# A change to a kernel

A Trainium2 kernel in raw Bass. Each change is traced through the code before it is run; then its result is given, and at the end why.

## The inputs

From the reference program:

~~~python
D_MODEL = 1024
BATCH = 1
SEQ = 256
DEPTH = 2
N_EVEN = (DEPTH + 1) // 2
N_ODD = DEPTH // 2
DN_ALPHA = (2.0 * DEPTH) ** 0.25
DN_BETA = (8.0 * DEPTH) ** -0.25
LN_EPS = 1e-5
NEG = -1e30
Q_BLOCK = 128
GM_WIDTH = D_MODEL // 2
GM_GROUPS = 4
GM_GROUP_DIM = GM_WIDTH // GM_GROUPS
GM_CHUNK = 128
MLA_HEADS = 8
MLA_NOPE = 64
MLA_ROPE = 32
MLA_V = 64
MLA_Q_RANK = D_MODEL // 4
MLA_KV_RANK = D_MODEL // 8
ROPE_BASE = 10000.0
AB_IN = 2 * GM_WIDTH + MLA_Q_RANK + MLA_KV_RANK + MLA_ROPE
AB_MIX = GM_WIDTH + MLA_HEADS * MLA_V
AB_SPLITS = (GM_WIDTH, 2 * GM_WIDTH, 2 * GM_WIDTH + MLA_Q_RANK,
             2 * GM_WIDTH + MLA_Q_RANK + MLA_KV_RANK)
NSA_HEADS = 16
NSA_GROUPS = 2
NSA_HPG = NSA_HEADS // NSA_GROUPS
NSA_DH = 64
NSA_CMP_LEN = 32
NSA_CMP_STRIDE = 16
NSA_CMP_HIDDEN = 256
NSA_SEL_LEN = 64
NSA_TOPK = 8
NSA_SEL_QBLOCK = 64
NSA_WINDOW = 512
NSA_BRANCHES = 3
NSA_KV = NSA_GROUPS * NSA_DH
C_MIX = NSA_HEADS * NSA_DH
NSA_FORCE = 1e4
MOE_GROUPS = 4
def setup_inputs(seed=0):
    out = dict(first_inputs(seed))
    for name, value in second_inputs(seed + 1).items():
        if name != "x":
            out[name + "_2"] = value
    return out
def setup_inputs(seed=0):
    import zlib
    import numpy as np
    out = dict(_drawn_inputs(seed))
    spreads = {}
    factors = {'ab_gm_ln_g': 2.713,
     'ab_gm_ln_b': 5.992,
     'ab_mla_q_norm': 4.85,
     'ab_mla_kv_norm': 3.336,
     'c_cmp_pos': 3.599,
     'c_gate_b': 4.971,
     'moe_b_rg': 4.641,
     'moe_b_re': 6.495,
     'q_gain_2': 8.0,
     'k_gain_2': 8.0,
     'conv_b_2': 3.816,
     'ln_g_2': 4.524,
     'ln_b_2': 5.206,
     'beta_attn_2': 5.353,
     'beta_conv_2': 5.39,
     'final_g_2': 2.839}
    for name, (base, spread) in spreads.items():
        noise = np.random.default_rng([zlib.crc32(name.encode()), seed]).standard_normal(out[name].shape)
        drawn = base * np.exp(spread * noise) if base else spread * noise
        out[name] = __import__('jax').numpy.asarray(drawn.astype(out[name].dtype))
    for name, factor in factors.items():
        out[name] = (out[name] * factor).astype(out[name].dtype)
    return out
~~~

## The kernel

This version passes the check below. Parts that the changes do not touch are left out, as marked.

~~~python
import math
from contextlib import ExitStack
import numpy as np
import concourse.bass as bass
from concourse import mybir
F32 = mybir.dt.float32
F32R = mybir.dt.float32r
BF16 = mybir.dt.bfloat16
U32 = mybir.dt.uint32
I32 = mybir.dt.int32
ALU = mybir.AluOpType
ACT = mybir.ActivationFunctionType
AX_X = mybir.AxisListType.X
P = 128
SEQ = 256
NT = SEQ // P
D = 1024
KD = D // P
CHUNK = 256
BANK = 512
UNIT = 1024
LOWEST = -3.0e38
NEG = -1e30
LN_EPS = 1e-5
RMS_EPS = 1e-6
DEPTH = 2
ALPHA = (2.0 * DEPTH) ** 0.25
GM_W, GM_G = 512, 4
Q_RANK, KV_RANK, ROPE = 256, 128, 32
MLA_H, NOPE, MLA_V = 8, 64, 64
MLA_D = NOPE + ROPE
NSA_H, NSA_G, DH = 16, 2, 64
CMP_LEN, CMP_STRIDE, CMP_HID = 32, 16, 256
N_CMP = SEQ // CMP_STRIDE - CMP_LEN // CMP_STRIDE + 1
MOE_G, MOE_E, MOE_HID = 4, 8, 256
N_EXP = MOE_G * MOE_E
Q_HEADS, KV_HEADS = 8, 2
QW, KVW, CONV_W, CONV_K = 512, 128, 512, 31
PEER_H, PEER_K, PEER_TOP = 8, 128, 16
STOP = None
class Program:
    def __init__(self, nc, ctx):
        self.nc, self.ctx = nc, ctx
        self.engine = {"tensor": nc.tensor, "vector": nc.vector, "scalar": nc.scalar,
                       "gpsimd": nc.gpsimd, "sync": nc.sync}
        self.done = {e: ctx.enter_context(nc.semaphore(f"{e}_done")) for e in self.engine}
        self.count = {e: 0 for e in self.engine}
        self.passed = {e: {} for e in self.engine}
    def wait(self, engine, tokens):
        for sem, value in tokens:
            if value > self.passed[engine].get(sem.name, 0):
                self.passed[engine][sem.name] = value
                self.engine[engine].wait_ge(sem, value)
    def op(self, engine, issue, *after):
        if engine != "tensor" and self.count[engine]:
            after += ((self.done[engine], self.count[engine]),)
        self.wait(engine, after)
        self.count[engine] += 1
        issue(self.engine[engine]).then_inc(self.done[engine], 1)
        return (self.done[engine], self.count[engine])
    def quiet(self, engine, issue, *after):
        self.wait(engine, after)
        issue(self.engine[engine])
    def dma(self, queue, dst, src, sem):
        self.engine[queue].dma_start(dst, src).then_inc(sem, 16)
    def latest(self, engine):
        return (self.done[engine], self.count[engine])
    def stage(self):
        tokens = [t for t in map(self.latest, ("tensor", "vector", "scalar", "gpsimd")) if t[1]]
        for e in ("tensor", "vector", "scalar", "gpsimd"):
            self.wait(e, tokens)
class Ring:
    def __init__(self, prog, name, queue, slots, width):
        self.prog, self.queue, self.n = prog, queue, slots
        self.buf = [prog.ctx.enter_context(prog.nc.sbuf_tensor(f"{name}{i}", [P, width], F32))
                    for i in range(slots)]
        self.sem = [prog.ctx.enter_context(prog.nc.semaphore(f"{name}_filled{i}"))
                    for i in range(slots)]
        self.fills = [0] * slots
        self.free = [()] * slots
        self.at = 0
    def load(self, *moves):
        s = self.at % self.n
        self.at += 1
        assert self.free[s] is not None, "the slot is in use"
        self.prog.wait(self.queue, self.free[s])
        self.free[s] = None
        for source, place in moves:
            self.fills[s] += 16
            self.prog.dma(self.queue, place(self.buf[s]), source, self.sem[s])
        return s, self.buf[s], (self.sem[s], self.fills[s])
    def release(self, s, *tokens):
        self.free[s] = tokens
def build(nc, A, out):
    with ExitStack() as ctx:
        _build(nc, ctx, A, out)
def _build(nc, ctx, A, out):
    p = Program(nc, ctx)
    def sb(name, shape, dt=F32):
        return ctx.enter_context(nc.sbuf_tensor(name, shape, dt))
    def PE(f, *after):
        return p.op("tensor", f, *after)
    def V(f, *after):
        return p.op("vector", f, *after)
    def S(f, *after):
        return p.op("scalar", f, *after)
    def G(f, *after):
        return p.op("gpsimd", f, *after)
    psum = [ctx.enter_context(nc.psum_tensor(f"bank{i}", [P, BANK], F32)) for i in range(8)]
    bank_free = [() for _ in range(8)]
    weights = Ring(p, "weight", "sync", 5, UNIT)
    vectors = Ring(p, "vector_param", "gpsimd", 2, D)
    def pair(name, shape):
        return sb(name + "_hi", shape, F32R)[:], sb(name + "_lo", shape, F32R)[:]
    SPLITS = 5
    splits = [pair(f"split{i}", [P, UNIT]) for i in range(SPLITS)]
    split_free = [() for _ in range(SPLITS)]
# ... lines 118 to 123 left out
    ones = sb("ones", [P, P])
    iota = sb("iota", [P, P])
    causal = sb("causal", [P, NT, SEQ])
    ARENA = 21376
    arena = sb("arena", [P, ARENA])
    top = [0]
    def fresh():
        p.stage()
        top[0] = 0
    def room(shape, parts=P, dt=F32):
        n = int(np.prod(shape))
        a = arena[0:parts, top[0]:top[0] + n]
        top[0] += n
        assert top[0] <= ARENA, top[0]
        if dt is BF16:
            a = a[:, 0:n // 2]
            top[0] -= n // 2
        if dt is not F32:
            a = a.bitcast(dt)
        if len(shape) == 2:
            a = a.rearrange("p (a b) -> p a b", a=shape[0])
        elif len(shape) == 3:
            a = a.rearrange("p (a b c) -> p a b c", a=shape[0], b=shape[1])
        elif len(shape) == 4:
            a = a.rearrange("p (a b c d) -> p a b c d", a=shape[0], b=shape[1], c=shape[2])
        return a
    def constant(name, tile):
        s = ctx.enter_context(nc.semaphore(f"{name}_loaded"))
        p.dma("scalar", tile, A[name], s)
        return (s, 16)
    t_ident = constant("c_ident", ident[:])
    t_iota = constant("c_iota", iota[:])
    t_causal = constant("c_causal", causal[:])
    t_ones = V(lambda e: e.memset(ones[:], 1.0))
    t_x = constant("x", x_rows[:])
    t_ctx = constant("ctx_2", ctx_rows[:])
    def bcast(ap, shape):
        return ap.broadcast_to(shape)
    def product(bank_ap, pairs, *after):
        for i, (lhsT, rhs, *tok) in enumerate(pairs):
            last = i == len(pairs) - 1
            f = lambda e, l=lhsT, r=rhs, a=(i == 0), z=last: e.matmul(bank_ap, l, r, start=a, stop=z)
            if last:
                return PE(f, *after, *tok)
            p.quiet("tensor", f, *after, *tok)
    def product3(bank_ap, pairs, *after):
        return product(bank_ap, [x for (l, r, *tok) in pairs for x in
                                 ((l[0], r[0], *tok), (l[0], r[1]), (l[1], r[0]))], *after)
    def at(parts, *index):
        return parts[0][index], parts[1][index]
    def split(parts, src, *after, engine=V):
        tok = S(lambda e: e.activation(parts[0], src, ACT.Copy), *after)
        return engine(lambda e: e.tensor_tensor(parts[1], src, parts[0].bitcast(F32), ALU.subtract), tok)
    announced, landed, ready = [], [], []
    def announce(*units):
        announced.extend(units)
    def shaped(buf, shape):
        n = int(np.prod(shape))
        return buf[:, 0:n] if len(shape) == 1 else buf[:, 0:n].rearrange("p (a b) -> p a b", a=shape[0])
    def feed():
        moved = True
        while moved:
            moved = False
# ... lines 187 to 191 left out
            if landed and split_free[i] is not None:
# ... lines 193 to 199 left out
                moved = True
    def take(shape, fed=True):
        if fed:
            feed()
        unit = ready.pop(0)
        assert list(unit[0][0].shape[1:]) == list(shape), (unit[0][0].shape, shape)
        return unit
    evac_turn = [0]
    def copy_out(dst, src, *after):
        evac_turn[0] += 1
        if evac_turn[0] % 2:
            return S(lambda e: e.activation(dst, src, ACT.Copy), *after)
        return V(lambda e: e.tensor_copy(dst, src), *after)
    def to_cols(dst, rows, n, banks, *after, evac=None):
        tokens = []
# ... lines 215 to 232 left out
    HK = KD // 2
    def announce_chunks(w, *chunks):
        for c0, cn in chunks:
            announce(*[(w[i * HK * P:(i + 1) * HK * P, c0:c0 + cn].rearrange("(k p) n -> p k n", p=P), (HK, cn))
                       for i in range(2)])
    def take_chunk(cn):
        units = [take((HK, cn)) for _ in range(2)]
        return (lambda k, cols: at(units[k // HK][0], slice(None), k % HK, cols),
                [u[1] for u in units], [u[2] for u in units])
    def release_splits(numbers, *tokens):
        for i in numbers:
            split_free[i] = tokens
    def project_rows(cols, cn, bank, *after):
        wt, numbers, tok = take_chunk(cn)
        for t in range(NT):
            o = psum[bank][:, t * CHUNK:t * CHUNK + cn]
            done = product3(o, [(at(cols, slice(None), k, slice(t * P, (t + 1) * P)), wt(k, slice(0, cn)))
                                for k in range(KD)], *after, *tok, *bank_free[bank])
        release_splits(numbers, done)
        return psum[bank][:].rearrange("p (t n) -> p t n", t=NT)[:, :, 0:cn], done
    def project_cols(cols, bank, *after):
        wt, numbers, tok = take_chunk(CHUNK)
        for j in range(2):
            o = psum[bank][:, j * SEQ:(j + 1) * SEQ]
            done = product3(o, [(wt(k, slice(j * P, (j + 1) * P)), at(cols, slice(None), k)) for k in range(KD)],
                            *after, *tok, *bank_free[bank])
        release_splits(numbers, done)
        return psum[bank][:].rearrange("p (j t) -> p j t", j=2), done
    def vector_row(*sources):
        at, moves = 0, []
        for v in sources:
            n = v.shape[0]
            moves.append((v.partition_broadcast(P), lambda b, a=at, n=n: b[:, a:a + n]))
            at += n
        return vectors.load(*moves)
    small = sb("small", [P, 128])
    small_at = [0]
    def tiny(n):
        if small_at[0] + n > 128:
            small_at[0] = 0
        a = small[:, small_at[0]:small_at[0] + n]
        small_at[0] += n
        return a
    def inv_root(dst, src, eps, *after):
        tok = V(lambda e: e.tensor_scalar(dst, src, eps, None, ALU.add), *after)
        tok = S(lambda e: e.activation(dst, dst, ACT.Sqrt), tok)
        return V(lambda e: e.reciprocal(dst, dst), tok)
    def normalise(dst, src, width, *after):
        n = -(-width // 512)
        w = width // n
        stats, mv, rstd = tiny(6 * n), tiny(2), tiny(1)
        for i in range(n):
            tok = V(lambda e, i=i: e.bn_stats(stats[:, 6 * i:6 * i + 6], src[:, w * i:w * (i + 1)]),
                    *after)
        tok = V(lambda e: e.bn_aggr(mv, stats), tok)
        tok = inv_root(rstd, mv[:, 1:2], LN_EPS, tok)
        return V(lambda e: e.tensor_scalar(dst, src, mv[:, 0:1], rstd, ALU.subtract, ALU.mult), tok)
    def rms_factor(src, width, scratch, eps, *after):
        ms, r = tiny(1), tiny(1)
        tok = V(lambda e: e.tensor_tensor_reduce(scratch, src, src, 1.0 / width, 0.0, ALU.mult,
                                                 ALU.add, ms), *after)
        return r, inv_root(r, ms, eps, tok)
    def affine_rows(rows, g, b, scratch_tok):
        sg, bg, tg = vector_row(g)
        sb_, bb, tb = vector_row(b)
        toks = []
        for t in range(NT):
            a = V(lambda e, t=t: e.tensor_tensor(rows[:, t, :], rows[:, t, :], bg[:, 0:g.shape[0]], ALU.mult),
                  scratch_tok[t], tg)
            toks.append(V(lambda e, t=t: e.tensor_tensor(rows[:, t, :], rows[:, t, :], bb[:, 0:g.shape[0]],
                                                         ALU.add), a, tb))
        vectors.release(sg, toks[-1])
        vectors.release(sb_, toks[-1])
        return toks
    def post_norm(g, b, residual_toks):
        toks = [normalise(x_rows[:, t, :], x_rows[:, t, :], D, residual_toks[t]) for t in range(NT)]
        return affine_rows(x_rows, g, b, toks)
    def add_scaled_residual(c0, cn, ps, done):
        return [V(lambda e, t=t: e.scalar_tensor_tensor(
            out=x_rows[:, t, c0:c0 + cn], in0=x_rows[:, t, c0:c0 + cn], scalar=ALPHA,
            in1=ps[:, t, :], op0=ALU.mult, op1=ALU.add), done) for t in range(NT)]
    def attention(tile, heads, nk, q_of, k_of, v_of, scale, mask, finish, bufs, *after):
        masked, prob, prob_t, neg_max, sums = bufs
        hg = BANK // nk
# ... lines 317 to 352 left out
        def flips(g):
            b = 2 + g % 2
            for i in range(4):
                tok = PE(lambda e, i=i: e.transpose(psum[b][:, i * P:(i + 1) * P],
                                                    prob[g % 3][:, i * P:(i + 1) * P], ident[:]),
                         *exp_tok[g], *bank_free[b])
            prob_free[g] = (tok,)
            tok = copy_out(prob_t[g % 3], psum[b][:], tok, *pt_free.get(g - 3, ()))
            bank_free[b] = (tok,)
            t_tok[g] = tok
        def values(g):
            for i in range(hg):
                h = order[g * hg + i]
                b = 4 + (h // 8) % 2
                o = psum[b][:, (h % 8) * DH:(h % 8 + 1) * DH]
                tok = product(o, [(prob_t[g % 3][:, (i * kt + j) * P:(i * kt + j + 1) * P], v_of(h, j))
                                  for j in range(kt)], t_tok[g], *bank_free[b])
                if (g * hg + i) % 8 == 7:
                    h -= h % 8
                    bank_free[b] = finish(h, psum[b][:].rearrange("p (h d) -> p h d", h=8),
                                          sums[:, h:h + 8], tok)
            pt_free[g] = (tok,)
# ... lines 375 to 381 left out
    def attention_buffers():
        return ([room([BANK]) for _ in range(2)], [room([BANK]) for _ in range(3)],
                [room([BANK]) for _ in range(3)], room([NSA_H]), room([NSA_H]))
    def mixer_0():
# ... lines 386 to 391 left out
        toks = {}
# ... lines 393 to 395 left out
        for j, (_, cn, dst, first) in enumerate(parts_of_h):
# ... lines 397 to 409 left out
        s_pos = ctx.enter_context(nc.semaphore("positions_loaded"))
        p.wait("scalar", [p.latest("vector")])
        p.dma("scalar", pos_i, A["positions"], s_pos)
        p.dma("scalar", freq, A["c_freq"], s_pos)
        tok = V(lambda e: e.tensor_copy(pos, pos_i), (s_pos, 32))
        tok = V(lambda e: e.tensor_tensor(ang, bcast(pos.unsqueeze(2), [P, NT, half]),
                                          bcast(freq.unsqueeze(1), [P, NT, half]), ALU.mult), tok)
        tok = V(lambda e: e.tensor_scalar(turns, ang, 1.0 / (2 * math.pi), None, ALU.mult), tok)
        magic = 1.5 * 2.0 ** 23
        tok = V(lambda e: e.tensor_scalar(turns, turns, magic, None, ALU.add), tok)
        tok = V(lambda e: e.tensor_scalar(turns, turns, magic, None, ALU.subtract), tok)
# ... lines 421 to 450 left out
        QD = MLA_H * MLA_D
# ... lines 452 to 477 left out
        tok = None
# ... lines 479 to 492 left out
        for j, (dst, src) in enumerate(((qc, q_rows), (kc, k_rows))):
# ... lines 494 to 529 left out
            def finish(h0, ps, sums, tok, t=t):
                tok = V(lambda e: e.reciprocal(inv, sums), tok)
                tok = V(lambda e: e.tensor_tensor(
                    mix[:, t, GM_W:].rearrange("p (h d) -> p h d", h=8), ps,
                    bcast(inv.unsqueeze(2), [P, 8, DH]), ALU.mult), tok)
                t_mix.append(tok)
                return (tok,)
# ... lines 537 to 541 left out
        toks = output_projection(mix, A["ab_w_o"][0], add_scaled_residual, x_cols, *t_mix)
        return post_norm(A["ln1_g"][0], A["ln1_b"][0], toks)
    def rotate(x1, x2, o1, o2, c, s, a1, a2, *after):
        t1 = V(lambda e: e.tensor_tensor(a1, x1, s, ALU.mult), *after)
        t2 = V(lambda e: e.tensor_tensor(a2, x2, s, ALU.mult), *after)
        t3 = V(lambda e: e.tensor_tensor(o1, x1, c, ALU.mult), t1, t2)
        t3 = V(lambda e: e.tensor_tensor(o1, o1, a2, ALU.subtract), t3)
        t4 = V(lambda e: e.tensor_tensor(o2, x2, c, ALU.mult), t3)
        return V(lambda e: e.tensor_tensor(o2, o2, a1, ALU.add), t4)
    def output_projection(mix_rows, w, add, cols, *after, evac=None):
        t_cols = to_cols(cols, lambda k, t: mix_rows[:, t, k * P:(k + 1) * P], KD, (0, 1, 2, 3), *after,
                         evac=evac)
        toks = None
        announce_chunks(w, *[(c0, CHUNK) for c0 in range(0, D, CHUNK)])
        for j, c0 in enumerate(range(0, D, CHUNK)):
            b = 4 + j % 2
            ps, done = project_rows(cols, CHUNK, b, *t_cols)
            toks = add(c0, CHUNK, ps, done)
            bank_free[b] = tuple(toks)
        return toks
    def moe(layer, t_in):
        fresh()
        t_cols = to_cols(x_cols, lambda k, t: x_rows[:, t, k * P:(k + 1) * P], KD, (0, 1, 2, 3), *t_in)
        NL = MOE_G + N_EXP
# ... lines 566 to 570 left out
        for now, before in zip(ups + [[]], [[]] + downs):
# ... lines 572 to 580 left out
        tok = V(lambda e: e.tensor_tensor(lg, psum[6][:, 0:NT * NL].rearrange("p (t n) -> p t n", t=NT),
                                          bcast(rb[:, 0:NL].unsqueeze(1), [P, NT, NL]), ALU.add), done, t_rb)
        bank_free[6] = (tok,)
# ... lines 584 to 586 left out
        tok = V(lambda e: e.memset(g8, LOWEST), tok)
        tok = V(lambda e: e.tensor_copy(g8[:, :, 0:MOE_G], lg[:, :, 0:MOE_G]), tok)
# ... lines 589 to 592 left out
        tok = V(lambda e: e.tensor_copy(gsel, gi[:, :, 0]), tok)
        tok = V(lambda e: e.tensor_tensor(ohg, bcast(iota[:, 0:MOE_G].unsqueeze(1), [P, NT, MOE_G]),
                                          bcast(gsel.unsqueeze(2), [P, NT, MOE_G]), ALU.is_equal), tok, t_iota)
        ge, gsum = room([NT, MOE_G]), room([NT])
        tok = V(lambda e: e.tensor_tensor(ge, lg[:, :, 0:MOE_G], bcast(gm8[:, :, 0:1], [P, NT, MOE_G]),
                                          ALU.subtract), tok)
# ... lines 599 to 604 left out
        tok = V(lambda e: e.tensor_reduce(esel, picked, AX_X, ALU.add), tok)
# ... lines 606 to 609 left out
        tok = V(lambda e: e.tensor_tensor(p2, em8[:, :, 1], em8[:, :, 0], ALU.subtract), tok)
        t_p2 = S(lambda e: e.activation(p2, p2, ACT.Exp), tok)
        tok = V(lambda e: e.tensor_copy(eif, ei[:, :, 0:2]), tok)
        tok = V(lambda e: e.tensor_reduce(gsum, ge, AX_X, ALU.add), tok, t_ge)
        tok = V(lambda e: e.scalar_tensor_tensor(out=p1, in0=p2, scalar=1.0, in1=gsum, op0=ALU.add,
                                                 op1=ALU.mult), tok, t_p2)
        tok = V(lambda e: e.reciprocal(p1, p1), tok)
        tok = V(lambda e: e.tensor_tensor(p2, p2, p1, ALU.mult), tok)
# ... lines 618 to 624 left out
        tok = V(lambda e: e.tensor_tensor(oh1, oh1, oh2, ALU.add), tok)
# ... lines 626 to 679 left out
    def store(rows, *after):
        s = ctx.enter_context(nc.semaphore("stored"))
        p.wait("sync", after)
        p.dma("sync", out.rearrange("b (t p) d -> p (b t) d", p=P), rows, s)
        p.wait("sync", [(s, 16)])
    def mixer_1(t_in):
# ... lines 686 to 695 left out
        s_sw = ctx.enter_context(nc.semaphore("swap_loaded"))
        p.wait("scalar", [p.latest("vector"), p.latest("tensor")])
        p.dma("scalar", swap, A["c_swap"], s_sw)
        t_swap = (s_sw, 16)
        NG = 3 * NSA_H
# ... lines 701 to 741 left out
        tok = V(lambda e: e.tensor_tensor(gates, ps, bcast(gb[:, 0:NG].unsqueeze(1), [P, NT, NG]), ALU.add),
                done, t_gb)
        bank_free[4] = (tok,)
        vectors.release(sv, tok)
        t_gate = S(lambda e: e.activation(gates, gates, ACT.Sigmoid), tok)
        NB = NSA_G * N_CMP
# ... lines 748 to 752 left out
        s_pc = ctx.enter_context(nc.semaphore("cmp_pos_loaded"))
        p.wait("scalar", [p.latest("vector")])
        p.dma("scalar", pos_col, A["cmp_pos_t"], s_pc)
        hid_rows = room([CMP_HID])
        PER = 4
# ... lines 758 to 799 left out
        def q_of(h, ts):
            half = (h % 2) * DH
            return q[half:half + DH, h // 2, ts]
        cmask = room([NT, 3, N_CMP])
        s_cm = ctx.enter_context(nc.semaphore("cmp_mask_loaded"))
# ... lines 805 to 858 left out
                def finish(h0, ps, sums, tok, t=t, br=br):
                    tok = V(lambda e: e.reciprocal(factor, sums), tok)
                    g0 = (br + 1) * NSA_H + h0
                    tok = V(lambda e: e.tensor_tensor(factor, factor, gates[:, t, g0:g0 + 8], ALU.mult), tok)
                    tok = V(lambda e: e.tensor_tensor(part, ps, bcast(factor.unsqueeze(2), [P, 8, DH]),
                                                      ALU.mult), tok)
                    o = o_rows[:, t, h0 * DH:(h0 + 8) * DH].rearrange("p (h d) -> p h d", h=8)
                    t_o.append(V(lambda e: e.tensor_tensor(o, o, part, ALU.add), tok))
                    return (tok,)
# ... lines 868 to 872 left out
        toks = output_projection(o_rows, A["c_w_o"][0], add_scaled_residual, x_cols, *t_o)
        return post_norm(A["ln1_g"][1], A["ln1_b"][1], toks)
    NMOD = 6 * KD
# ... lines 876 to 879 left out
    def modulation():
        c2, bm = room([KD, 2]), room([DEPTH, NMOD])
        s_c = ctx.enter_context(nc.semaphore("conditions_loaded"))
        p.wait("scalar", [p.latest("vector"), p.latest("tensor")])
        for dst, n in ((c2, "cond"), (bm, "b_mod_t"), (rope_cos[:], "c_rope_cos"), (rope_sin[:], "c_rope_sin")):
            p.dma("scalar", dst, A[n], s_c)
# ... lines 886 to 915 left out
    def spread_gate(l, stream, first, *after):
        diag = room([KD, P])
        tok = V(lambda e: e.tensor_tensor(diag, bcast(ident[:].unsqueeze(1), [P, KD, P]),
                                          bcast(mod[l][:, first:first + KD, stream].unsqueeze(2), [P, KD, P]),
                                          ALU.mult), *after, t_ident)
        for h in range(2):
            done = product(psum[6 + h][:, :], [(ones[:], diag[:, 4 * h:4 * h + 4, :])], tok, t_ones,
                           *bank_free[6 + h])
            tok2 = V(lambda e: e.tensor_copy(gate_row[:, h * 512:(h + 1) * 512], psum[6 + h][:, :]), done)
            bank_free[6 + h] = (tok2,)
        return tok2
    def modulated_cols(dst, rows, l, shift, stream, after):
        normed = room([NT, D])
        toks = []
# ... lines 930 to 934 left out
        def evac(k0, ps, tok):
            m = moved[k0 // 2 % 2]
            for k in (k0, k0 + 1):
                sc, sh = mod[l][:, shift + KD + k, stream:stream + 1], mod[l][:, shift + k, stream:stream + 1]
                tok = V(lambda e: e.tensor_scalar(m[:, k - k0, :], ps[:, k - k0, :], sc, sh, ALU.mult, ALU.add),
                        tok)
            return split(at(dst, slice(None), slice(k0, k0 + 2)), m, tok)
# ... lines 942 to 944 left out
    def qkv(cols, l, with_q, rotary, key_at, after):
        NHEAD = Q_HEADS + KV_HEADS
# ... lines 947 to 949 left out
        toks = []
        chunks = (0, 256, 512) if with_q else (512,)
        announce_chunks(w_in, *[(c0, CHUNK) for c0 in chunks])
        for j, c0 in enumerate(chunks):
            b = 4 + j % 2
            ps, done = project_rows(cols, CHUNK, b, *after)
            if c0 < QW:
                tok = (copy_out(flat[:, :, c0:c0 + CHUNK], ps, done),)
            else:
                tok = (copy_out(flat[:, :, QW:QW + KVW], ps[:, :, 0:KVW], done),)
                tok += (copy_out(val_rows[:, key_at // P:key_at // P + NT, :], ps[:, :, KVW:], *tok),)
            bank_free[b] = tok
            toks += tok
        h0 = 0 if with_q else Q_HEADS
        nh = NHEAD - h0
        sg, gains, t_g = vectors.load(
# ... lines 966 to 972 left out
        for t in range(NT):
# ... lines 974 to 991 left out
            tok = V(lambda e, t=t: e.tensor_copy(kdup, bcast(qk[:, t, Q_HEADS:, :].unsqueeze(2),
                                                             [P, KV_HEADS, 2, DH])), tok, p.latest("tensor"))
            for g in range(KV_HEADS):
                done = PE(lambda e, g=g: e.transpose(psum[6][:, g * P:(g + 1) * P],
# ... lines 996 to 1001 left out
            if with_q:
# ... lines 1003 to 1009 left out
                out_toks.append(kt)
        vectors.release(sg, p.latest("vector"))
        return q_cols, out_toks + toks
    def conformer(cols, l, dst, after):
        NC = CONV_W // P
        PAD = CONV_K // 2
        w_in = A["w_in_2"][l]
        g = room([NC, SEQ + 2 * PAD])
        y = room([NC, SEQ])
        a, gt = room([NC, SEQ]), room([2, SEQ])
        cw = room([NC, CONV_K + 1])
        s_cw = ctx.enter_context(nc.semaphore(f"conv_w_loaded_{len(param_sems)}"))
        param_sems[len(param_sems)] = s_cw
        p.wait("scalar", [p.latest("vector"), p.latest("tensor")])
        p.dma("scalar", cw, A["conv_wb_t"][l], s_cw)
        tok = V(lambda e: e.memset(g, 0.0))
        U0 = QW + 2 * KVW
        t_a = []
        announce_chunks(w_in, *[(U0 + i * CONV_W + j * CHUNK, CHUNK) for j in range(2) for i in range(2)])
        for j in range(2):
            ps, done = project_cols(cols, 4, *after)
            t_a.append(copy_out(a[:, 2 * j:2 * j + 2, :], ps, done))
            bank_free[4] = (t_a[-1],)
            ps, done = project_cols(cols, 5, *after)
            tok = S(lambda e, ps=ps: e.activation(gt, ps, ACT.Sigmoid), done, p.latest("vector"))
            bank_free[5] = (tok,)
            tok = V(lambda e, j=j: e.tensor_tensor(g[:, 2 * j:2 * j + 2, PAD:PAD + SEQ], a[:, 2 * j:2 * j + 2, :],
                                                   gt, ALU.mult), tok, t_a[-1])
        for i in range(CONV_K):
            for c in range(NC):
                w, src = cw[:, c, i:i + 1], g[:, c, i:i + SEQ]
                if i == 0:
                    tok = V(lambda e, c=c, w=w, src=src: e.tensor_scalar(
                        y[:, c, :], src, w, cw[:, c, CONV_K:], ALU.mult, ALU.add), tok, (s_cw, 16))
                else:
                    tok = V(lambda e, c=c, w=w, src=src: e.scalar_tensor_tensor(
                        out=y[:, c, :], in0=src, scalar=w, in1=y[:, c, :], op0=ALU.mult, op1=ALU.add), tok)
        t_rows = []
        for t in range(NT):
            for c in range(NC):
                done = PE(lambda e, c=c, t=t: e.transpose(psum[6 + t][:, c * P:(c + 1) * P],
                                                          y[:, c, t * P:(t + 1) * P], ident[:]),
                          tok, *bank_free[6 + t])
            t_rows.append(copy_out(dst[:, t, :], psum[6 + t][:, :], done))
            bank_free[6 + t] = (t_rows[-1],)
        t_rows = [normalise(dst[:, t, :], dst[:, t, :], CONV_W, t_rows[t]) for t in range(NT)]
        t_rows = affine_rows(dst, A["ln_g_2"][l], A["ln_b_2"][l], t_rows)
        return S(lambda e: e.activation(dst, dst, ACT.Silu), *t_rows)
    def merge(l, o_attn, o_conv, rows, after):
        beta = room([KD])
        s_b = ctx.enter_context(nc.semaphore(f"beta_loaded_{len(param_sems)}"))
        param_sems[len(param_sems)] = s_b
        p.wait("scalar", [p.latest("vector"), p.latest("tensor")])
        p.dma("scalar", beta, A["beta_t"][l], s_b)
        scratch = room([QW])
        toks = []
        for src in (o_attn, o_conv):
# ... lines 1067 to 1071 left out
        def evac(k0, ps, tok):
            m = moved[k0 // 2 % 2]
            tok = V(lambda e: e.tensor_tensor(m, ps, bcast(beta[:, k0:k0 + 2].unsqueeze(2), [P, 2, SEQ]),
                                              ALU.mult), tok, (s_b, 16))
            return split(at(x_cols, slice(None), slice(k0, k0 + 2)), m, tok)
        t_cols = to_cols(x_cols, lambda k, t: (o_attn[:, t, k * P:(k + 1) * P] if k < QW // P else
                                               o_conv[:, t, (k * P - QW):(k * P - QW) + P]),
                         KD, (0, 1, 2, 3), *toks, evac=evac)
# ... lines 1080 to 1090 left out
    def attend(l, rows, stream, nk, after):
# ... lines 1092 to 1095 left out
        p.stage()
        key_at = 0 if stream else SEQ
        q_cols, t_qkv = qkv(x_cols, l, True, not stream, key_at, t_cols)
        o_attn, o_conv = room([NT, QW]), room([NT, CONV_W])
        inv = room([8])
# ... lines 1101 to 1103 left out
            def finish(h0, ps, sums, tok, t=t):
                tok = V(lambda e: e.reciprocal(inv, sums), tok)
                t_o.append(V(lambda e: e.tensor_tensor(o_attn[:, t, :].rearrange("p (h d) -> p h d", h=8), ps,
                                                       bcast(inv.unsqueeze(2), [P, 8, DH]), ALU.mult), tok))
                return (t_o[-1],)
# ... lines 1109 to 1115 left out
    def peer(l, rows, stream, t_in):
        fresh()
        spread_gate(l, stream, 5 * KD, t_in)
        t_cols = modulated_cols(x_cols, rows, l, 3 * KD, stream, [t_in])
        top[0] = 0
        p.stage()
        HT = PEER_H * PEER_TOP
        slots = room([3, SEQ])
        w_parts = room([3, SEQ], dt=BF16)
        NQ = 4
        KQ = PEER_K // NQ
        TB = SEQ // KQ
        dense = [room([SEQ, KQ])]
        hot2 = [room([TB, PEER_K], dt=BF16) for _ in range(2)]
        apart = [room([TB, PEER_K], dt=BF16) for _ in range(2)]
        hot1 = room([TB, KQ], dt=BF16)
        hot1w = [room([TB, 3, KQ], dt=BF16) for _ in range(2)]
        act = [room([SEQ]) for _ in range(2)]
        scaled = room([SEQ])
        kept = top[0]
        q = room([PEER_H, SEQ])
        keys = room([PEER_H, PEER_K])
        s_k = ctx.enter_context(nc.semaphore(f"peer_keys_loaded_{l}{stream}"))
        p.wait("scalar", [p.latest("vector"), p.latest("tensor")])
        p.dma("scalar", keys, A["peer_keys_t"][l], s_k)
        t_q = []
        announce_chunks(A["peer_wq_2"][l], *[(j * CHUNK, CHUNK) for j in range(4)])
        for j in range(4):
# ... lines 1144 to 1147 left out
        NS = 2 * PEER_H
        score = room([NS, PEER_K])
        best2 = room([NS, PEER_TOP])
        key_u = room([NS, PEER_TOP], dt=U32)
        key_f = room([NS, PEER_TOP])
        flat_score = score.rearrange("p i k -> p (i k)")
        cand = flat_score.rearrange("p (h a b) -> p h a b", h=PEER_H, a=PEER_TOP)
        pick = flat_score.rearrange("p (s k) -> p s k", k=PEER_TOP)
        best, place_u = room([PEER_H, PEER_TOP]), room([PEER_H, PEER_TOP], dt=U32)
        row_u, col_u = room([HT], dt=U32), room([HT], dt=U32)
        row_f, col_f = room([HT]), room([HT])
        chosen = room([2, HT])
        wsum = room([PEER_H])
        t_slots, t_parts = [], []
        dense_tok, read_dense = {}, {}
        hot_free, hot2_tok, hot1_tok, built = {}, {}, {}, {}
        distance, apart_free, apart_at = {}, [(), ()], [0]
        S2 = [P, TB, PEER_K]
        def key_slots(n, c):
            t0 = n % KQ * TB
            return slots[:, c, t0:t0 + TB].unsqueeze(2)
        def second_distance(n, squared=True):
            i = apart_at[0] % 2
            apart_at[0] += 1
            d = apart[i]
            tok = G(lambda e: e.tensor_tensor(d, bcast(iota[:].unsqueeze(1), S2), bcast(key_slots(n, 1), S2),
                                              ALU.subtract), t_slots[n % KQ * TB // P], *apart_free[i])
            if squared:
                tok = G(lambda e: e.tensor_tensor(d, d, d, ALU.mult), tok)
            distance[n] = (i, squared, tok)
        def second_hots(n):
            i, squared, tok = distance[n]
            if not squared:
                tok = S(lambda e: e.activation(apart[i], apart[i], ACT.Square), tok)
            hot2_tok[n] = S(lambda e: e.activation(hot2[n % 2], apart[i], ACT.Relu, bias=1.0, scale=-1.0),
                            tok, *hot_free.get(n - 2, ()))
            apart_free[i] = (hot2_tok[n],)
        def second_hots_at_once(n):
            hot2_tok[n] = V(lambda e: e.tensor_tensor(hot2[n % 2], bcast(iota[:].unsqueeze(1), S2),
                                                      bcast(key_slots(n, 1), S2), ALU.is_equal),
                            t_slots[n % KQ * TB // P], *hot_free.get(n - 2, ()))
        def first_hots(n):
            qt, t0 = n // KQ, n % KQ * TB
            s1, s3 = [P, TB, KQ], [P, TB, 3, KQ]
            tok = V(lambda e: e.tensor_tensor(hot1, bcast(iota[:, qt * KQ:(qt + 1) * KQ].unsqueeze(1), s1),
                                              bcast(key_slots(n, 0), s1), ALU.is_equal), t_slots[n % KQ * TB // P])
            parts = w_parts[:, :, t0:t0 + TB].rearrange("p c t -> p t c")
            hot1_tok[n] = V(lambda e: e.tensor_tensor(hot1w[n % 2], bcast(hot1.unsqueeze(2), s3),
                                                      bcast(parts.unsqueeze(3), s3), ALU.mult),
                            tok, t_parts[n % KQ * TB // P], *hot_free.get(n - 2, ()))
        def build_batch(n):
            qt, j = divmod(n, KQ)
            i, t0, b = n % 2, j * TB, 2 + n % 2
            for m in range(TB):
                for c in range(3):
                    f = lambda e: e.matmul(psum[b][:, m * KQ:(m + 1) * KQ], hot2[i][:, m, :], hot1w[i][:, m, c, :],
                                           start=(c == 0), stop=(c == 2))
                    if m == TB - 1 and c == 2:
                        done = PE(f)
                    else:
                        p.quiet("tensor", f, hot2_tok[n], hot1_tok[n], *bank_free[b])
            hot_free[n] = (done,)
            built[n] = done
        def keep_batch(n):
            qt, j = divmod(n, KQ)
            t0, b = j * TB, 2 + n % 2
            tok = S(lambda e: e.activation(dense[qt % 2][:, t0:t0 + TB, :],
                                           psum[b][:, 0:TB * KQ].rearrange("p (t k) -> p t k", t=TB), ACT.Copy),
                    built[n], *read_dense.get(qt - 2, ()))
            bank_free[b] = (tok,)
            dense_tok[qt] = tok
        def weight_parts(ts, after):
            rest = act[0][:, ts]
            tok = V(lambda e: e.tensor_copy(w_parts[:, 0, ts], slots[:, 2, ts]), after)
            tok = V(lambda e: e.tensor_tensor(rest, slots[:, 2, ts], w_parts[:, 0, ts], ALU.subtract), tok)
            tok = V(lambda e: e.tensor_copy(w_parts[:, 1, ts], rest), tok)
            tok = V(lambda e: e.tensor_tensor(rest, rest, w_parts[:, 1, ts], ALU.subtract), tok)
            return V(lambda e: e.tensor_copy(w_parts[:, 2, ts], rest), tok)
        EARLY, EVERY = P // TB, 7
        ticks, early = [0], [0]
        def early_batch():
            n = early[0]
            early[0] += 1
            if n == 0:
                second_distance(0)
            if n + 1 < EARLY:
                second_distance(n + 1)
            second_hots(n)
            first_hots(n)
            if n >= 1:
                keep_batch(n - 1)
            build_batch(n)
            if n == EARLY - 1:
                keep_batch(n)
        def tick():
            ticks[0] += 1
            if t_slots and ticks[0] % EVERY == 0 and early[0] < EARLY:
                early_batch()
        def top16(values, best, index, after):
            steps = (lambda e, i: e.max(best(i)[:, 0:8], values[i]),
                     lambda e, i: e.max_index(index(i)[:, 0:8], best(i)[:, 0:8], values[i]),
                     lambda e, i: e.match_replace(values[i], best(i)[:, 0:8], values[i], LOWEST),
                     lambda e, i: e.max(best(i)[:, 8:16], values[i]),
                     lambda e, i: e.max_index(index(i)[:, 8:16], best(i)[:, 8:16], values[i]))
            for f in steps:
                for i in range(len(values)):
                    after = V(lambda e: f(e, i), after)
                    tick()
            return after
        for t in range(NT):
            ts = slice(t * P, (t + 1) * P)
            for b in range(4):
                c, h0 = b % 2, b // 2 * 4
                half = c * DH
                for h in range(h0, h0 + 4):
                    done = PE(lambda e: e.matmul(
                        psum[b][:, (h - h0) * P:(h - h0 + 1) * P], q[half:half + DH, h, ts],
                        keys[half:half + DH, h, :], start=True, stop=True), *t_q, (s_k, 16), *bank_free[b])
                tok = copy_out(score[:, 2 * h0 + c:2 * h0 + c + 7:2, :],
                               psum[b][:, :].rearrange("p (i k) -> p i k", k=PEER_K), done, p.latest("vector"))
                bank_free[b] = (tok,)
            tok = top16([score[:, i, :] for i in range(NS)], lambda i: best2[:, i, :], lambda i: key_u[:, i, :],
                        p.latest("scalar"))
            tok = V(lambda e: e.tensor_copy(key_f, key_u), tok)
            halves = best2.rearrange("p (h c) k -> p h c k", c=2)
# ... lines 1273 to 1279 left out
            tok = V(lambda e: e.tensor_tensor(w3, w3, bcast(wsum.unsqueeze(2), [P, PEER_H, PEER_TOP]),
                                              ALU.subtract), tok)
            tok = S(lambda e: e.activation(w3, w3, ACT.Exp), tok)
            tok = V(lambda e: e.tensor_reduce(wsum, w3, AX_X, ALU.add), tok)
# ... lines 1284 to 1291 left out
            for c, place in enumerate((row_f, col_f)):
                tok = V(lambda e: e.tensor_tensor(
                    pick, bcast(iota[:, 0:PEER_TOP].unsqueeze(1), [P, HT, PEER_TOP]),
                    bcast(place.unsqueeze(2), [P, HT, PEER_TOP]), ALU.is_equal), tok)
                pick4 = pick.rearrange("p (h s) k -> p h s k", h=PEER_H)
                keys4 = key_f.rearrange("p (h c) k -> p h c k", c=2)[:, :, c, :].unsqueeze(2)
# ... lines 1298 to 1303 left out
            bank_free[6] = (tok,)
            t_slots.append(tok)
            t_parts.append(weight_parts(ts, tok))
            tick()
        while early[0] < EARLY:
            early_batch()
        top[0] = kept
        dense.append(room([SEQ, KQ]))
        ahead = [n for n in range(EARLY, KQ) if n % 3 != 2]
        second_distance(ahead.pop(0), False)
        second_distance(ahead.pop(0), False)
        for n in range(EARLY, KQ):
            first_hots(n)
            if n in distance:
                second_hots(n)
                if ahead:
                    second_distance(ahead.pop(0), False)
            else:
                second_hots_at_once(n)
            if n > EARLY:
                keep_batch(n - 1)
            build_batch(n)
        keep_batch(KQ - 1)
        hidden_tok, act_tok, scaled_tok, round_tok, parts_tok, parts_free = {}, {}, {}, {}, {}, {}
        us = [(A["peer_u_t"][l, i].rearrange("p (k e) -> p k e", k=KD), (KD, P)) for i in range(PEER_K)]
        vs = [(A["peer_v_2"][l, i * P:(i + 1) * P, :], (D,)) for i in range(PEER_K)]
        LAG = 3
        for i in range(PEER_K + LAG):
            announce(*us[i:i + 1], *(vs[i - LAG:i - LAG + 1] if i >= LAG else ()))
        def scaled_parts(i1):
            return at(hidden_parts[i1 % 2], slice(None), i1 // 2 % 2)
        def hidden(i1):
            ut, number, tw = take((KD, P), False)
            b = i1 % 2
            done = product3(psum[b][:, 0:SEQ], [(at(ut, slice(None), k), at(x_cols, slice(None), k))
                                                for k in range(KD)], tw, *t_cols, *bank_free[b])
            release_splits([number], done)
            hidden_tok[i1] = done
        def activate(i1):
            b = i1 % 2
            tok = S(lambda e: e.activation(act[b], psum[b][:, 0:SEQ], ACT.Gelu), hidden_tok[i1],
                    *scaled_tok.get(i1 - 2, ()))
            bank_free[b] = (tok,)
            act_tok[i1] = tok
        def weigh(i1):
            qt, kk = divmod(i1, KQ)
            tok = V(lambda e: e.tensor_tensor(scaled, act[i1 % 2], dense[qt % 2][:, :, kk], ALU.mult),
                    act_tok[i1], dense_tok[qt], *parts_tok.get(i1 - 1, ()))
            read_dense[qt] = (tok,)
            scaled_tok[i1] = (tok,)
        def round_part(i1):
            round_tok[i1] = S(lambda e: e.activation(scaled_parts(i1)[0], scaled, ACT.Copy), *scaled_tok[i1],
                              *parts_free.get(i1 - 4, ()))
        def rest_part(i1):
            hi, lo = scaled_parts(i1)
            tok = V(lambda e: e.tensor_tensor(lo, scaled, hi.bitcast(F32), ALU.subtract), round_tok[i1])
            parts_tok[i1] = (tok,)
# ... lines 1361 to 1440 left out
        toks = []
# ... lines 1442 to 1460 left out
def host_layout(inputs):
    a = {n: np.asarray(v) for n, v in inputs.items()}
    def tiles(v):
        return v.reshape(NT, P, -1).transpose(1, 0, 2)
# ... lines 1465 to 1478 left out
    d["c_iota"] = np.tile(np.arange(P, dtype=np.float32), (P, 1))
# ... lines 1480 to 1484 left out
    d["c_freq"] = np.tile(f.astype(np.float32), (P, 1))
# ... lines 1486 to 1498 left out
    row, col = (np.repeat(np.arange(SEQ // 64), 64), np.tile(np.arange(64), SEQ // 64))
# ... lines 1500 to 1511 left out
def kernel(**inputs):
    import concourse.bacc as bacc
    from concourse.bass_utils import run_bass_kernel_spmd
    nc = bacc.Bacc("TRN2", target_bir_lowering=False, num_devices=1)
    arrays, aps = {}, {}
    for name, a in host_layout(inputs).items():
        arrays[f"in_{name}"] = a
        aps[name] = nc.dram_tensor(f"in_{name}", a.shape, mybir.dt.from_np(a.dtype), kind="ExternalInput").ap()
    out = nc.dram_tensor("out_0_dram", (1, SEQ, D), F32, kind="ExternalOutput").ap()
    build(nc, aps, out)
    r = run_bass_kernel_spmd(nc, [arrays], core_ids=[0])
    return r.results[0]["out_0_dram"]
~~~

## The check

Each version is built for the chip and then run in the instruction-level simulator with its race detector on. The run must end, and the outputs must be finite and agree with the reference within bounds. A version can fail by a data race, a semaphore race, a deadlock, NaN or inf, wrong values, a read of memory that it has not written, or a refusal by the build. The simulator fills memory that was never written with NaN and refuses most reads of bytes that still belong to an earlier tile. The race detector takes semaphore waits and drains, with what follows from them, as order. Queue order serves between TensorE's matmuls and transposes, except in the row-tile case below; on another engine it does not order a compute instruction's write after an earlier compute instruction's read, whatever the distance. It also counts as data races, when nothing orders them, two engines on one PSUM bank and 32-partition quadrant, reads included; two matmuls from different row tiles of one tiling mode into one bank and quadrant; and two Pool instructions in which different Q7 cores both read or both write the same 16 partitions, the cores being counted from each operand's start partition. A wait on an engine's compute instruction covers its earlier compute instructions. Most reads of SBUF or PSUM bytes last written under another tensor's name are refused, padding included.

## Change 1, to the kernel above

~~~diff
--- before.py
+++ after.py
@@ -51,8 +51,8 @@
             if value > self.passed[engine].get(sem.name, 0):
                 self.passed[engine][sem.name] = value
                 self.engine[engine].wait_ge(sem, value)
-    def op(self, engine, issue, *after):
-        if engine != "tensor" and self.count[engine]:
+    def op(self, engine, issue, *after, beside=False):
+        if engine != "tensor" and self.count[engine] and not beside:
             after += ((self.done[engine], self.count[engine]),)
         self.wait(engine, after)
         self.count[engine] += 1
@@ -102,6 +102,8 @@
         return p.op("tensor", f, *after)
     def V(f, *after):
         return p.op("vector", f, *after)
+    def V_beside(f, *after):
+        return p.op("vector", f, *after, beside=True)
     def S(f, *after):
         return p.op("scalar", f, *after)
     def G(f, *after):
@@ -1035,21 +1037,22 @@
             bank_free[5] = (tok,)
             tok = V(lambda e, j=j: e.tensor_tensor(g[:, 2 * j:2 * j + 2, PAD:PAD + SEQ], a[:, 2 * j:2 * j + 2, :],
                                                    gt, ALU.mult), tok, t_a[-1])
+        toks = [tok] * NC
         for i in range(CONV_K):
             for c in range(NC):
                 w, src = cw[:, c, i:i + 1], g[:, c, i:i + SEQ]
                 if i == 0:
-                    tok = V(lambda e, c=c, w=w, src=src: e.tensor_scalar(
-                        y[:, c, :], src, w, cw[:, c, CONV_K:], ALU.mult, ALU.add), tok, (s_cw, 16))
+                    toks[c] = V_beside(lambda e, c=c, w=w, src=src: e.tensor_scalar(
+                        y[:, c, :], src, w, cw[:, c, CONV_K:], ALU.mult, ALU.add), toks[c], (s_cw, 16))
                 else:
-                    tok = V(lambda e, c=c, w=w, src=src: e.scalar_tensor_tensor(
-                        out=y[:, c, :], in0=src, scalar=w, in1=y[:, c, :], op0=ALU.mult, op1=ALU.add), tok)
+                    toks[c] = V_beside(lambda e, c=c, w=w, src=src: e.scalar_tensor_tensor(
+                        out=y[:, c, :], in0=src, scalar=w, in1=y[:, c, :], op0=ALU.mult, op1=ALU.add), toks[c])
         t_rows = []
         for t in range(NT):
             for c in range(NC):
                 done = PE(lambda e, c=c, t=t: e.transpose(psum[6 + t][:, c * P:(c + 1) * P],
                                                           y[:, c, t * P:(t + 1) * P], ident[:]),
-                          tok, *bank_free[6 + t])
+                          toks[c], *bank_free[6 + t])
             t_rows.append(copy_out(dst[:, t, :], psum[6 + t][:, :], done))
             bank_free[6 + t] = (t_rows[-1],)
         t_rows = [normalise(dst[:, t, :], dst[:, t, :], CONV_W, t_rows[t]) for t in range(NT)]
@@ -1128,7 +1131,7 @@
         dense = [room([SEQ, KQ])]
         hot2 = [room([TB, PEER_K], dt=BF16) for _ in range(2)]
         apart = [room([TB, PEER_K], dt=BF16) for _ in range(2)]
-        hot1 = room([TB, KQ], dt=BF16)
+        hot1 = [room([TB, KQ], dt=BF16) for _ in range(2)]
         hot1w = [room([TB, 3, KQ], dt=BF16) for _ in range(2)]
         act = [room([SEQ]) for _ in range(2)]
         scaled = room([SEQ])
@@ -1161,6 +1164,7 @@
         t_slots, t_parts = [], []
         dense_tok, read_dense = {}, {}
         hot_free, hot2_tok, hot1_tok, built = {}, {}, {}, {}
+        distance1 = {}
         distance, apart_free, apart_at = {}, [(), ()], [0]
         S2 = [P, TB, PEER_K]
         def key_slots(n, c):
@@ -1189,12 +1193,25 @@
         def first_hots(n):
             qt, t0 = n // KQ, n % KQ * TB
             s1, s3 = [P, TB, KQ], [P, TB, 3, KQ]
-            tok = V(lambda e: e.tensor_tensor(hot1, bcast(iota[:, qt * KQ:(qt + 1) * KQ].unsqueeze(1), s1),
+            tok = V(lambda e: e.tensor_tensor(hot1[0], bcast(iota[:, qt * KQ:(qt + 1) * KQ].unsqueeze(1), s1),
                                               bcast(key_slots(n, 0), s1), ALU.is_equal), t_slots[n % KQ * TB // P])
             parts = w_parts[:, :, t0:t0 + TB].rearrange("p c t -> p t c")
-            hot1_tok[n] = V(lambda e: e.tensor_tensor(hot1w[n % 2], bcast(hot1.unsqueeze(2), s3),
+            hot1_tok[n] = V(lambda e: e.tensor_tensor(hot1w[n % 2], bcast(hot1[0].unsqueeze(2), s3),
                                                       bcast(parts.unsqueeze(3), s3), ALU.mult),
                             tok, t_parts[n % KQ * TB // P], *hot_free.get(n - 2, ()))
+        def first_distance(n):
+            h, s1 = hot1[n % 2], [P, TB, KQ]
+            tok = G(lambda e: e.tensor_tensor(h, bcast(iota[:, n // KQ * KQ:(n // KQ + 1) * KQ].unsqueeze(1), s1),
+                                              bcast(key_slots(n, 0), s1), ALU.subtract),
+                    t_slots[n % KQ * TB // P])
+            tok = S(lambda e: e.activation(h, h, ACT.Square), tok)
+            distance1[n] = S(lambda e: e.activation(h, h, ACT.Relu, bias=1.0, scale=-1.0), tok)
+        def product_hots(n):
+            t0, s3 = n % KQ * TB, [P, TB, 3, KQ]
+            parts = w_parts[:, :, t0:t0 + TB].rearrange("p c t -> p t c")
+            hot1_tok[n] = G(lambda e: e.tensor_tensor(hot1w[n % 2], bcast(hot1[n % 2].unsqueeze(2), s3),
+                                                      bcast(parts.unsqueeze(3), s3), ALU.mult),
+                            distance1[n], t_parts[n % KQ * TB // P], *hot_free.get(n - 2, ()))
         def build_batch(n):
             qt, j = divmod(n, KQ)
             i, t0, b = n % 2, j * TB, 2 + n % 2
@@ -1228,12 +1245,15 @@
         def early_batch():
             n = early[0]
             early[0] += 1
-            if n == 0:
-                second_distance(0)
-            if n + 1 < EARLY:
-                second_distance(n + 1)
+            for m in range(n + (n > 0), min(n + 2, EARLY)):
+                if m % 4 != 3:
+                    first_distance(m)
+                second_distance(m, False)
             second_hots(n)
-            first_hots(n)
+            if n % 4 != 3:
+                product_hots(n)
+            else:
+                first_hots(n)
             if n >= 1:
                 keep_batch(n - 1)
             build_batch(n)
@@ -1249,11 +1269,12 @@
                      lambda e, i: e.match_replace(values[i], best(i)[:, 0:8], values[i], LOWEST),
                      lambda e, i: e.max(best(i)[:, 8:16], values[i]),
                      lambda e, i: e.max_index(index(i)[:, 8:16], best(i)[:, 8:16], values[i]))
+            toks = [after] * len(values)
             for f in steps:
                 for i in range(len(values)):
-                    after = V(lambda e: f(e, i), after)
+                    toks[i] = V_beside(lambda e: f(e, i), toks[i])
                     tick()
-            return after
+            return toks[-1]
         for t in range(NT):
             ts = slice(t * P, (t + 1) * P)
             for b in range(4):
~~~

### Trace

1. The hunks in order.
 - `op` gains `beside`, which drops the wait on the engine's own latest instruction.
 - `V_beside` is a vector op with that flag.
 - `conformer`: the taps on `y[:, c, :]` keep a token per `c`; the transposes into banks 6 and 7 wait on `toks[c]`.
 - `hot1` becomes a list of two bf16 tiles.
 - The dict `distance1` is added.
 - `first_hots` uses `hot1[0]` for every `n`. New `first_distance` (Pool, then ScalarE twice) writes `hot1[n % 2]`. New `product_hots` (Pool) reads `hot1[n % 2]` and writes `hot1w[n % 2]`.
 - `early_batch` issues distances one batch ahead and picks `product_hots` or `first_hots` by `n % 4`.
 - `top16` keeps a token per row `i` and issues through `V_beside`.

2. `op` and tokens. `self.count[engine] += 1` still runs for every op, so vector_done still counts each instruction. A wait on one covers the earlier ones, and only VectorE increments it. Skipping a wait leaves no second incrementer, so no semaphore race arises here.

3. `conformer`. NC = 512 / 128 = 4. Let the last gating multiply be token N.
 - i=0: c=0 waits N and the DMA semaphore at 16, then gets N+1; c=1..3 get N+2..N+4. Their writes are `y[:, 0]` to `y[:, 3]`, which are disjoint.
 - i=1, c=0 waits N+1, the writer of `y[:, 0]`. The middle trip i=15, c=2 waits N+4·14+3, the previous writer of `y[:, 2]`. i=30, c=3 waits the i=29, c=3 token.
 - `g` and `cw` are only read there. The transpose of chunk c waits `toks[c]`, and the next ordinary `V` waits the whole count. Neighbours touch different columns, so this closes.

4. Space. TB = 256 // 32 = 8, so one `hot1` tile takes 8·32/2 = 128 words.
 - Up to `kept`: 768 + 384 + 8192 + 1024 + 1024 + 256 + 768 + 512 + 256 = 13184 words.
 - The second `dense` adds 8192, giving 21376 words, or 85504 bytes. `ARENA = 21376` and the assertion is `top[0] <= ARENA`, so the equality is allowed.
 - The other peak: 13184 + 2048 (`q`) + 1024 (`keys`) + 2048 (`score`) + 768 (`best2`, `key_u`, `key_f`) + 256 (`best`, `place_u`) + 512 + 256 (`chosen`) + 8 = 20104 words, 80416 bytes, leaving 5088 bytes. Printed lines fit; rooms in the omitted lines cannot be added.

5. Legality of the new operands. `first_distance` reads `iota` and `slots` in SBUF and writes bf16 in SBUF from Pool. `product_hots` likewise stays in SBUF. The Trainium skill's PSUM page bars Pool from PSUM, and no PSUM operand appears. The differences are integers within ±127, exact in bf16. Their squares are 0 or at least 1, so `Relu(1 - d)` gives exactly 0 or 1. The arithmetic closes.

6. `top16`. The first call passes `p.latest("scalar")`. Each score bank leaves by `copy_out`, which alternates ScalarE and VectorE. Can a VectorE copy be uncovered?
 - If b=3 is evacuated by ScalarE, that copy waited `p.latest("vector")`, which covers b=2.
 - If b=3 goes to VectorE, `score` rows 9, 11, 13, 15 are written by a vector copy that no wait of the first `max` pass names.
 - The parity of `evac_turn` depends on copies in omitted lines, `to_cols` among them. This remains possible, not certain. From the second step on, the wait on the first `max` covers everything.

7. `early_batch` range. EARLY = 128 // 8 = 16. n=0: m in range(0, 2), so 0 and 1. n=1: m=2. n=2: m=3, where `first_distance` is skipped. n=3: m=4. n=15: range(16, 16) is empty. Each batch gets one `second_distance`, and each `n % 4 != 3` gets one `first_distance` before `product_hots(n)`. No key is missing, and nothing waits on a later issue.

8. `hot1` ownership, by hand.
 - n=0: `first_distance(0)` writes `hot1[0]`, `first_distance(1)` writes `hot1[1]`, and `product_hots(0)` reads `hot1[0]`.
 - n=1: `first_distance(2)` writes `hot1[0]`. Its Pool op waits Pool's own latest, which covers `product_hots(0)`. `product_hots(1)` reads `hot1[1]`.
 - n=2: `product_hots(2)` reads `hot1[0]` on Pool.
 - n=3: `first_distance(4)` runs first and writes `hot1[4 % 2]`, which is `hot1[0]`: Pool subtract, ScalarE Square, ScalarE Relu. Then `n % 4 == 3` selects `first_hots(3)`, whose first op writes `hot1[0]` on VectorE.
 
9. Does anything order that VectorE write? Its arguments are `t_slots[n % KQ * TB // P]`, which is `t_slots[0]`, plus the vector's own latest. `t_slots[0]` was made before any early batch. Could an earlier VectorE instruction have waited on Pool or ScalarE late enough?
 - `first_distance(4)` is issued within the same `early_batch` call, just before. Between them come only `second_distance(4, False)` on Pool and `second_hots(3)` on ScalarE; neither makes VectorE wait.
 - No wait in the other direction exists: the Pool subtract for 4 waits `t_slots[0]` and Pool's own latest; Square and Relu wait their chain and ScalarE's latest. None names the later VectorE instruction.
 - The VectorE write of `hot1[0]` is therefore unordered against the Pool write and the ScalarE reads and writes of the same 8·32 bf16 elements. The engines synchronise only through semaphores, as the Trainium skill's architecture page states.

10. Nearby pairs. `product_hots(2)` reads `hot1[0]` on Pool; the first op of `first_hots(3)` names no Pool token covering it either. The second op waits `hot_free[1]`, but after the write is issued. At n=4, `product_hots(4)` waits `distance1[4]`, not VectorE, and reads `hot1[0]`, which batch 3's one-hot may have replaced. The same recurs at n=7 with m=8 and n=11 with m=12. Were the VectorE write to land last, batch 4 would multiply the first keys of tokens 24..31 instead of 32..39, giving wrong values too.

11. Is the path always reached? Once `t_slots` is non-empty, ticks issue the batches, and `while early[0] < EARLY` issues any remainder. Batch 3 is built in every `peer` call.

12. `hot1w`: `product_hots(n)` and `first_hots(n)` write slot n % 2 after `hot_free[n-2]`, the last matmul that read it. `build_batch` waits `hot1_tok[n]` from either engine. This closes. `apart` is covered by `apart_free`.

13. Weighing. The certain fault is the shared `hot1[0]` at n=3: VectorE against Pool and ScalarE with no wait either way. The copy parity in `top16` is a possible earlier race of the same kind. Wrong values would be a consequence of the first. The forecast is a data race.

Verdict before the run: it fails with a data race (chance of passing: 3 in 100).

### Result

The version failed with a data race.

~~~text
RaceCondition: Single-core race (core 0)
READ(arena) without proper synchronization with prior op WRITE(arena) which is DVE instruction #1578, but this READ is only synchronized with DVE instructions through #1577.
Prior Instruction I-20156 : DVE TensorCopy wait:S[vector_done]>=1565 out=[dt.float32@arena_set+17408:[[21376, 128], [256, 4], [1, 128]]] in=[dt.float32@bank3_set:[[512, 128], [1, 512]]]  update:S[vector_done]++1
Current Instruction I-20167 : DVE Max out=[dt.float32@arena_set+18448:[[21376, 128], [1, 8]]] in=[dt.float32@arena_set+17408:[[21376, 128], [1, 128]]]  update:S[vector_done]++1
~~~

## Trying a fix

Step 6 found this fault: TensorCopy #1578 writes `score` row 9 at 17408 from bank 3; row 9's `Max` is covered only through #1577. `top16` must wait VectorE's latest once at its head. Steps 8 to 10's `hot1[0]` race also needs parity and last-use tokens.

~~~diff
--- before.py
+++ after.py
@@ -1194,8 +1194,9 @@
             qt, t0 = n // KQ, n % KQ * TB
             s1, s3 = [P, TB, KQ], [P, TB, 3, KQ]
-            tok = V(lambda e: e.tensor_tensor(hot1[0], bcast(iota[:, qt * KQ:(qt + 1) * KQ].unsqueeze(1), s1),
-                                              bcast(key_slots(n, 0), s1), ALU.is_equal), t_slots[n % KQ * TB // P])
+            tok = V(lambda e: e.tensor_tensor(hot1[n % 2], bcast(iota[:, qt * KQ:(qt + 1) * KQ].unsqueeze(1), s1),
+                                              bcast(key_slots(n, 0), s1), ALU.is_equal), t_slots[n % KQ * TB // P],
+                    *[hot1_tok[m] for m in (n - 2,) if m in hot1_tok])
             parts = w_parts[:, :, t0:t0 + TB].rearrange("p c t -> p t c")
-            hot1_tok[n] = V(lambda e: e.tensor_tensor(hot1w[n % 2], bcast(hot1[0].unsqueeze(2), s3),
+            hot1_tok[n] = V(lambda e: e.tensor_tensor(hot1w[n % 2], bcast(hot1[n % 2].unsqueeze(2), s3),
                                                       bcast(parts.unsqueeze(3), s3), ALU.mult),
                             tok, t_parts[n % KQ * TB // P], *hot_free.get(n - 2, ()))
@@ -1204,5 +1205,5 @@
             tok = G(lambda e: e.tensor_tensor(h, bcast(iota[:, n // KQ * KQ:(n // KQ + 1) * KQ].unsqueeze(1), s1),
                                               bcast(key_slots(n, 0), s1), ALU.subtract),
-                    t_slots[n % KQ * TB // P])
+                    t_slots[n % KQ * TB // P], *[hot1_tok[m] for m in (n - 2,) if m in hot1_tok])
             tok = S(lambda e: e.activation(h, h, ACT.Square), tok)
             distance1[n] = S(lambda e: e.activation(h, h, ACT.Relu, bias=1.0, scale=-1.0), tok)
@@ -1270,4 +1271,5 @@
                      lambda e, i: e.max(best(i)[:, 8:16], values[i]),
                      lambda e, i: e.max_index(index(i)[:, 8:16], best(i)[:, 8:16], values[i]))
+            p.wait("vector", [p.latest("vector")])
             toks = [after] * len(values)
             for f in steps:
~~~

The head wait covers every earlier vector copy, so all first-step `Max` reads are ordered while the rows stay independent. Batch 3 now writes `hot1[1]` after Pool's product for batch 1, and the distance for batch 5 waits batch 3's product. Every new wait names an earlier issued instruction, so no deadlock follows, and no space is added. The remaining risk is an order in the left-out lines that relied on VectorE waiting for TensorE in each early batch. Chance of passing: 85 in 100.

The patched version passed the check.

The run confirms that the patched version passes the check; it was not run on a chip. The patch cures the reported race, since the head wait covers the `score` copies on VectorE. After that wait the rows stay independent. On the shared `hot1` tiles it gives up only overlap that they forbid: batch 3's first one-hot, for example, now waits for Pool's product of batch 1. The head wait also holds the first `Max` of rows 0 to 8 until the b=3 copy is done, which those rows do not need. The `hot1` hunks were not tested alone, so the run does not prove them.

## Why change 1 failed

The deciding rule is the check's: a VectorE read of bytes that an earlier VectorE instruction wrote needs an order made by semaphore waits or drains, directly or through other engines. Before the change `V` waited for the one before it, and that chain protected these lines. The skill's VectorE page warns of stale same-engine reads, but measured that one intervening DVE op removes them. Nine `Max` instructions lie between, so on a chip likely only the checker objects (not run).

The trace in hindsight. Step 6 held the reported pair, rows 9, 11, 13, 15 included, but left it as "possible, not certain", and step 13 ranked it below `hot1[0]`; the forecast of a data race was therefore reached mainly by another pair.

The result settles step 6's doubt: the b=3 copy did run on VectorE. That parity rested on left-out lines, as the step said.

The `hot1[0]` race of steps 8 to 10 stands by the code, though no run shows it. The patched version lacks it: `first_hots` takes `hot1[n % 2]`, and both writers wait for `hot1_tok[n - 2]` where it exists.

To carry over. When a chain of same-engine waits is split into one token per row, check that the starting token covers, on every engine, each earlier write of the rows and each earlier read of what the chain overwrites, above all where a helper such as `copy_out` alternates engines.
